# A change to a kernel

A Trainium2 kernel in raw Bass. Each change is traced through the code before it is run; then its result is given, and at the end why.

## The inputs

From the reference program:

~~~python
D_MODEL = 1024
BATCH = 1
SEQ = 512
DEPTH = 1
CHUNK = 64
Q_BLOCK = 128
POOL_WIDTH = D_MODEL // 2
POOL_WINDOWS = (2, 4, 8, 16)
N_POOL_GROUPS = len(POOL_WINDOWS)
POOL_GROUP = POOL_WIDTH // N_POOL_GROUPS
SB_HEAD_DIM = 64
SB_HEADS = (D_MODEL // 2) // SB_HEAD_DIM
SB_WIDTH = SB_HEADS * SB_HEAD_DIM
IN_WIDTH = POOL_WIDTH + 3 * SB_WIDTH
N_BRANCHES = 2
D_FF = 4 * D_MODEL
RMS_EPS = 1e-6
DEPTH_2 = 2
N_META = 16
N_A_LAYERS = DEPTH_2 // 2
N_B_LAYERS = DEPTH_2 - N_A_LAYERS
NORM_EPS = 1e-6
GDN_QK_HEADS = 8
GDN_V_HEADS = 16
GDN_DK = 128
GDN_DV = 128
GDN_CONV = 4
GDN_CHUNK = 64
GDN_QK_W = GDN_QK_HEADS * GDN_DK
GDN_V_W = GDN_V_HEADS * GDN_DV
GDN_CONV_W = 2 * GDN_QK_W + GDN_V_W
GDN_IN_W = GDN_CONV_W + GDN_V_W + 2 * GDN_V_HEADS
MLA_HEADS = 16
MLA_NOPE = 128
MLA_ROPE = 64
MLA_V = 128
MLA_Q_RANK = 256
MLA_KV_RANK = 128
MLA_QK = MLA_NOPE + MLA_ROPE
MLA_V_W = MLA_HEADS * MLA_V
MLA_IN_W = MLA_Q_RANK + MLA_V_W
ROPE_THETA = 10000.0
def setup_inputs(seed=0):
    out = dict(first_inputs(seed))
    for name, value in second_inputs(seed + 1).items():
        if name != "x":
            out[name + "_2"] = value
    return out
def setup_inputs(seed=0):
    import zlib
    import numpy as np
    out = dict(_drawn_inputs(seed))
    spreads = {}
    factors = {'pool_scale': 3.732,
     'b_gate': 8.0,
     'g_post_mix': 3.021,
     'g_pre_mlp': 3.278,
     'g_post_mlp': 3.426,
     'pre_norm_2': 2.696,
     'post_norm_2': 3.822,
     'gdn_out_norm_2': 5.064,
     'kv_norm_2': 5.725,
     'kv_latent_norm_2': 5.904,
     'mla_q_latent_norm_2': 8.0}
    for name, (base, spread) in spreads.items():
        noise = np.random.default_rng([zlib.crc32(name.encode()), seed]).standard_normal(out[name].shape)
        drawn = base * np.exp(spread * noise) if base else spread * noise
        out[name] = __import__('jax').numpy.asarray(drawn.astype(out[name].dtype))
    for name, factor in factors.items():
        out[name] = (out[name] * factor).astype(out[name].dtype)
    return out
~~~

## The kernel

This version passes the check below. Parts that the changes do not touch are left out, as marked.

~~~python
import concourse.bass as bass
import numpy as np
from concourse import mybir
from contextlib import ExitStack
F32 = mybir.dt.float32
FR = mybir.dt.float32r
BF16 = mybir.dt.bfloat16
ALU = mybir.AluOpType
ACT = mybir.ActivationFunctionType
AX = mybir.AxisListType
P = 128
D = 1024
KT = D // P
SEQ, META = 512, 16
T = META + SEQ
HALF = T // 2
# ... lines 17 to 19 left out
NG = 4
HG = 4
UNITS = tuple((2 * p + a, i) for p in range(2) for a, i in
              ((0, 0), (1, 2), (0, 1), (1, 3), (1, 0), (0, 2), (1, 1), (0, 3)))
CHUNKS = 5
LATER = CHUNKS - 1
# ... lines 26 to 32 left out
P_GDN = P_FF + 64
P_KV = P_GDN + 64
# ... lines 35 to 47 left out
BLK = 16
# ... lines 49 to 75 left out
def two(ap):
    return ap.rearrange("p (a b) -> p a b", a=2)
def build(nc, A, out):
    ctx = ExitStack()
    with ctx:
# ... lines 81 to 84 left out
        with nc.sbuf_tensor("y_late", [P, KT * T], FR) as late:
            YX = late[:].rearrange("p (h k t) -> p h k t", h=2, k=4)
        X = sb("x_res", KT * T)[:].rearrange("p (k t) -> p k t", k=KT)
        x_home = nc.dram_tensor("x_home", (P, KT, T), F32).ap()
# ... lines 89 to 93 left out
        def level_mask(l, n):
            at = mats[0:n, META_LEVELS, BLK * l:BLK * (l + 1)] if n == META else \
# ... lines 96 to 122 left out
        F = sb("work", 9408)
        with nc.sbuf_tensor("y_split", [P, 2 * KT * T], FR) as yt:
            Y = yt[:].rearrange("p (h k t) -> p h k t", h=2, k=KT)
# ... lines 126 to 132 left out
        PS = ctx.enter_context(nc.psum_tensor("ps", [P, 8, 512], F32))
        def acc2(b):
            return PS[:, b:b + 2, 0:HALF]
# ... lines 136 to 141 left out
        NK = norm_scratch(F, 4224, T)
# ... lines 143 to 173 left out
        accT = F[:, 0:KT * T].rearrange("p (k t) -> p k t", k=KT)
# ... lines 175 to 237 left out
        def sem(name):
            if name not in sems:
                sems[name] = ctx.enter_context(nc.semaphore(name))
            return sems[name]
        landed = [sem(f"landed{i}") for i in range(RING)]
        hi_ready = sem("hi_ready")
        lo_ready = sem("lo_ready")
        used = sem("panel_used")
        def mat(i, n=P):
            return mats[0:n, i, 0:n]
        def col(name, i=0, n=P):
            return cols[0:n, COL[name] + i:COL[name] + i + 1]
        def turn(p, i, length):
            return p if i is None else p + i * length
        def split_high(act, p, i=None, length=0):
            s = p % RING
            rounds = 16 * (p // RING + 1)
            act.wait_ge(landed[s], rounds if i is None else rounds + i * (16 * length // RING))
            if p >= RING:
                act.wait_ge(used, turn(p - RING + 1, i, length))
            act.activation(wsp[:, s, 0, :], raw[:, s, :], ACT.Copy).then_inc(hi_ready, 1)
# ... lines 259 to 263 left out
        def mm3(pe, o, wh, wl, xh, xl, start, stop):
            pe.matmul(o, wh, xh, start=start, stop=False)
            pe.matmul(o, wh, xl, start=False, stop=False)
            return pe.matmul(o, wl, xh, start=False, stop=stop)
        def mm3t(pe, b, wh, wl, x, k, start, stop):
            for a in range(2):
                c = slice(a * HALF, (a + 1) * HALF)
                last = mm3(pe, PS[:, b + a, 0:HALF], wh, wl, x[:, 0, k, c], x[:, 1, k, c], start, stop)
            return last
        def panel(p, kt):
            s = p % RING
            c = slice(kt * P, (kt + 1) * P)
            return wsp[:, s, 0, c], wsp[:, s, 1, c]
        def tile_512(pe, p, b, x, i=None, length=0, x_ready=None, signal=True):
# ... lines 278 to 283 left out
            last.then_inc(used, 1)
        def tile_T(pe, p, b, x, i=None, length=0, x_ready=None):
            pe.wait_ge(lo_ready, turn(p + 1, i, length))
            for kt in range(KT):
                if x_ready is not None:
                    pe.wait_ge(*split_ready(x_ready, kt + 1))
                last = mm3t(pe, b, *panel(p, kt), x, kt, kt == 0, kt == KT - 1)
            last.then_inc(used, 1)
        NORMS = ["n1", "nA", "n2", "nB", "n3", "nC", "n4", "nD"]
        SPLITS = ["n1", "n2", "n3", "n4", "n5"]
        SCALED = ["n1", "n3"]
        ADDS = ["nA", "nB", "nC", "nD"]
        ON_PE = ["n3", "n4"]
        ON_DVE = ["n1", "nA", "n2", "nB", "nC", "nD"]
        POOL_ADDS = (3, 5, 7)
        DVE_ADDS = (0, 1, 2, 4, 6)
        COUNTED = {"norm_sq": (NORMS, KT), "norm_ln": (NORMS, 1), "norm_rs": (NORMS, 1), "norm_acc": (ON_PE, KT),
                   "norm_sum": (ON_DVE, KT - 2), "norm_mean": (ON_DVE, 1), "norm_branch": (ADDS, KT),
                   "norm_added": (ADDS, len(DVE_ADDS)), "norm_added_pool": (ADDS, len(POOL_ADDS)),
# ... lines 303 to 309 stand in the diff
        def split_ready(tag, k):
            return sem("norm_lo"), nth("norm_lo", tag, k)
        def added(tag, k):
            if k in POOL_ADDS:
                return sem("norm_added_pool"), nth("norm_added_pool", tag, POOL_ADDS.index(k) + 1)
            return sem("norm_added"), nth("norm_added", tag, DVE_ADDS.index(k) + 1)
        def squares_read(tag, k):
            if tag in ON_PE:
                return sem("norm_acc"), nth("norm_acc", tag, k + 1)
            return sem("norm_sum"), nth("norm_sum", tag, max(1, k))
        def norm_square(act, tag, src, N, kt, ready=None):
            if ready is not None:
                act.wait_ge(*ready(kt))
            if kt >= 2:
                act.wait_ge(*squares_read(tag, kt - 2))
            act.activation(N["sq"][kt % 2], src(kt), ACT.Square).then_inc(sem("norm_sq"), 1)
        def norm_squares(act, tag, src, N, ready=None):
            for kt in range(KT):
                norm_square(act, tag, src, N, kt, ready)
        def norm_sum_step(dve, tag, N, kt):
            dve.wait_ge(sem("norm_sq"), nth("norm_sq", tag, kt + 1))
            if kt > 1:
                dve.wait_ge(*squares_read(tag, kt - 1))
            dve.tensor_tensor(N["sum"], N["sq"][0] if kt == 1 else N["sum"], N["sq"][kt % 2],
                              ALU.add).then_inc(sem("norm_sum"), 1)
        def norm_sum(dve, tag, N):
            for kt in range(1, KT - 1):
                norm_sum_step(dve, tag, N, kt)
        def norm_mean(pe, tag, N, wide, b=4, m=MEAN_D):
            if tag in ON_PE:
                for kt in range(KT):
                    pe.wait_ge(sem("norm_sq"), nth("norm_sq", tag, kt + 1))
                    for a in range(2 if wide else 1):
                        w = HALF if wide else SEQ
                        last = pe.matmul(PS[:, b + a, 0:w], mat(m), N["sq"][kt % 2][:, a * w:(a + 1) * w],
                                         start=kt == 0, stop=kt == KT - 1)
                    last.then_inc(sem("norm_acc"), 1)
                return
            pe.wait_ge(*squares_read(tag, KT - 2))
            parts = ((b, slice(0, HALF)), (b + 1, slice(HALF, T))) if wide else ((b, slice(0, SEQ)),)
            for bank_, r in parts:
                pe.matmul(PS[:, bank_, 0:r.stop - r.start], mat(m), N["sum"][:, r], start=True, stop=False,
                          skip_group_check=True)
            pe.wait_ge(sem("norm_sq"), nth("norm_sq", tag, KT))
            for bank_, r in parts:
                last = pe.matmul(PS[:, bank_, 0:r.stop - r.start], mat(m), N["sq"][(KT - 1) % 2][:, r],
                                 start=False, stop=True, skip_group_check=True)
            last.then_inc(sem("norm_mean"), 1)
        def norm_rsqrt(act, tag, N, wide, b=4, to=None):
            if tag in ON_PE:
                act.wait_ge(*squares_read(tag, KT - 1))
            else:
                act.wait_ge(sem("norm_mean"), nth("norm_mean", tag, 1))
            src = acc2(b) if wide else PS[:, b, :]
            dst = two(N["rs"]) if wide else N["rs"]
            act.activation(dst, src, ACT.Ln, bias=col("eps")).then_inc(sem("norm_ln"), 1)
            act.wait_ge(sem("norm_ln"), nth("norm_ln", tag, 1))
            act.activation(N["rs"] if to is None else to, N["rs"], ACT.Exp, scale=-0.5).then_inc(sem("norm_rs"), 1)
        def norm_apply(dve, tag, src, gain, N, lo_at, need=None):
            dve.wait_ge(sem("norm_rs"), nth("norm_rs", need or tag, 1))
# ... lines 370 to 373 left out
                    dve.scalar_tensor_tensor(out=N["tmp"][kt % 2], in0=src(kt), scalar=col(gain, kt),
                                             in1=N["rs"], op0=ALU.mult, op1=ALU.mult)\
                       .then_inc(sem("norm_scaled"), 1)
                if kt:
                    dve.wait_ge(sem("norm_hi"), nth("norm_hi", tag, kt))
                    dve.tensor_tensor(lo_at(1, kt - 1), N["tmp"][(kt - 1) % 2],
                                      lo_at(0, kt - 1).bitcast(F32), ALU.subtract)\
                       .then_inc(sem("norm_lo"), 1)
# ... lines 382 to 384 left out
                act.activation(at(0, kt), N["tmp"][kt % 2], ACT.Copy).then_inc(sem("norm_hi"), 1)
        def norm_add(dve, tag, src, gain, N, c, rs):
            dve.wait_ge(sem("norm_rs"), nth("norm_rs", tag, 1))
# ... lines 388 to 390 left out
                dve.scalar_tensor_tensor(out=N["tmp"][kt % 2], in0=src(kt), scalar=col(gain, kt),
                                         in1=rs, op0=ALU.mult, op1=ALU.mult)\
                   .then_inc(sem("norm_branch"), 1)
                if kt in DVE_ADDS:
                    dve.wait_ge(sem("norm_branch"), nth("norm_branch", tag, kt + 1))
                    dve.tensor_tensor(X[:, kt, c], X[:, kt, c], N["tmp"][kt % 2], ALU.add)\
                       .then_inc(sem("norm_added"), 1)
            dve.wait_ge(*added(tag, KT - 1))
        def gained_high(act, tag, kt, dst, src, gain, ready=None):
            if ready is not None:
                act.wait_ge(*ready)
            act.activation(dst, src, ACT.Copy, scale=col(gain, kt)).then_inc(sem("norm_hi"), 1)
        def gained_low(dve, tag, kt, dst, src, gain, hi):
            dve.wait_ge(sem("norm_hi"), nth("norm_hi", tag, kt + 1))
            dve.scalar_tensor_tensor(out=dst, in0=src, scalar=col(gain, kt), in1=hi.bitcast(F32),
                                     op0=ALU.mult, op1=ALU.subtract).then_inc(sem("norm_lo"), 1)
        def norm_add_odd(pool, tag, N, c):
            for kt in POOL_ADDS:
                pool.wait_ge(sem("norm_branch"), nth("norm_branch", tag, kt + 1))
                pool.tensor_tensor(X[:, kt, c], X[:, kt, c], N["tmp"][1], ALU.add)\
                    .then_inc(sem("norm_added_pool"), 1)
        REAL, ALL = slice(META, T), slice(0, T)
# ... lines 413 to 437 left out
        def sigmoid(act, count, buf, out_ap):
            act.wait_ge(sem("sig_min"), count)
            act.activation(buf, buf, ACT.Ln, bias=1.0).then_inc(sem("sig_ln"), 1)
            act.wait_ge(sem("sig_ln"), count)
            act.activation(out_ap, buf, ACT.Exp, scale=-1.0).then_inc(sem("sigmoid"), 1)
# ... lines 443 to 445 left out
        def joined(ap, l, odd):
            if len(ap.shape) == 2:
                return ap.rearrange("p (q two b) -> p q two b", two=2, b=2 ** l)[:, :, odd, :]
            return ap.rearrange("p h (q two b) -> p h q two b", two=2, b=2 ** l)[:, :, :, odd, :]
        def gst(i, n, k):
            return i * n + k
        TAIL_HALVES = (slice(0, SEQ // 2), slice(SEQ // 2, SEQ))
# ... lines 453 to 459 stand in the diff
            return sem("norm_sq"), nth("norm_sq", "nD", KT * h + k + 1)
        def tail_sum(h, k):
            return sem("norm_sum"), nth("norm_sum", "nD", (KT - 2) * h + max(1, k))
        def tail_mean(h):
            return sem("norm_mean"), nth("norm_mean", "nD", h + 1)
        def tail_root(name, h):
            return sem(name), nth(name, "nD", h + 1)
        def tail_branch(h, k):
            return sem("norm_branch"), nth("norm_branch", "nD", KT * h + k + 1)
        def tail_done(h, k):
            if k in POOL_ADDS:
                return sem("norm_added_pool"), nth("norm_added_pool", "nD", len(POOL_ADDS) * h + POOL_ADDS.index(k) + 1)
            return sem("norm_added"), nth("norm_added", "nD", len(DVE_ADDS) * h + DVE_ADDS.index(k) + 1)
        MIX_HALVES = (slice(0, SEQ // 2), slice(SEQ // 2, SEQ))
        MIX_WHOLE = 4
        MIX_BANKS = (4, 5, 6, 7, 0, 1, 2, 3)
        def mix_tokens(h):
            return slice(META + MIX_HALVES[h].start, META + MIX_HALVES[h].stop)
# ... lines 478 to 482 left out
            return sem("norm_sq"), nth("norm_sq", "nA", j + 1 if j < MIX_WHOLE else j + 4 * h + 1)
        def mix_sum(h, j):
            return sem("norm_sum"), nth("norm_sum", "nA", j if j < MIX_WHOLE else j + 3 * h)
        def mix_mean(h):
            return sem("norm_mean"), nth("norm_mean", "nA", h + 1)
        def mix_root(name, h):
            return sem(name), nth(name, "nA", h + 1)
        def mix_branch(h, k):
            return sem("norm_branch"), nth("norm_branch", "nA", KT * h + k + 1)
        def mix_added(h, k):
            if k in POOL_ADDS:
                return sem("norm_added_pool"), nth("norm_added_pool", "nA", len(POOL_ADDS) * h + POOL_ADDS.index(k) + 1)
            return sem("norm_added"), nth("norm_added", "nA", len(DVE_ADDS) * h + DVE_ADDS.index(k) + 1)
        def mix_high(h, k):
            return sem("norm_hi"), nth("norm_hi", "n2", KT * h + k + 1)
        def mix_low(h, k):
            return sem("norm_lo"), nth("norm_lo", "n2", KT * h + k + 1)
        def two_passes(g, c):
            return g > 0 and 0 < c < LATER
        def square_high(g, c):
            whole = sum(CHUNKS + sum(two_passes(b, d) for d in range(CHUNKS)) for b in range(g))
            return sem("g_sqo"), whole + sum(1 + two_passes(g, d) for d in range(c + 1))
# ... lines 505 to 510 stand in the diff
        @block.sync
        def _(sp):
            for q in range(4):
                sp.dma_start(X[:, 2 * q:2 * q + 2, META:T], A["x"][:, 2 * q:2 * q + 2, :]).then_inc(x_part(q), 16)
            sp.dma_start(cols[:, :], A["cols"]).then_inc(sem("consts_in"), 16)
            sp.dma_start(mats[:, 0:NEG_TRIL_16, :], A["mats"][:, 0:NEG_TRIL_16, :]).then_inc(sem("consts_in"), 16)
# ... lines 517 to 520 left out
            sp.dma_start(X[:, :, 0:META], A["meta"]).then_inc(sem("late_in"), 16)
# ... lines 522 to 525 left out
            def refill(p, i=None, length=0):
                sp.wait_ge(lo_ready, turn(p + 1, i, length))
# ... lines 528 to 594 left out
        def _(pool):
# ... lines 596 to 604 left out
                    pool.tensor_tensor(X[:, k, c], X[:, k, c], N1["tmp"][1][:, MIX_HALVES[h]], ALU.add)\
                        .then_inc(sem("norm_added_pool"), 1)
# ... lines 607 to 619 left out
            def gdn_group(g, first):
# ... lines 621 to 624 left out
                def eliminate(k):
                    n = BLK - 1 - k
                    tmp = lane_tmp[:, 0:n * k].rearrange("p (i j) -> p i j", j=k)
# ... lines 628 to 666 left out
                    pool.wait_ge(sem("z_lo"), gst(g, 4, 0))
# ... lines 668 to 674 left out
                pool.tensor_tensor(TN[0][0:META, :, 0:META],
                                   mats[0:META, IDENT:IDENT + 1, 0:META].to_broadcast([META, HG, META]),
                                   C0[0][0:META, :, 0:META], ALU.subtract).then_inc(sem("g_t0"), 1)
                for k in range(3, NM):
                    mask(k)
                pool.wait_ge(sem("g_t16"), gst(g, LATER, LATER))
                low(8)
                for c in range(CHUNKS):
                    attend_mask(c)
                for j in range(9, 12 if first else 16):
                    low(j)
# ... lines 686 to 692 stand in the diff
            def mla_group(g, first):
                for j in range(MLA_FIRST if first else 12):
                    p, i, length = mla_panel(j, g)
                    split_low(pool, p + AHEAD, i, length)
            mla_loop(pool, mla_group)
            for p in range(PANELS - 4 + AHEAD, PANELS):
                split_low(pool, p)
            for h, r in enumerate(TAIL_HALVES):
                for k in POOL_ADDS:
                    pool.wait_ge(*tail_branch(h, k))
                    pool.tensor_tensor(X[:, k, real(r)], X[:, k, real(r)], N2r["tmp"][1][:, r], ALU.add)\
                        .then_inc(sem("norm_added_pool"), 1)
        @block.scalar
        def _(act):
            act.preload_act_table_set("natural_log_exp_and_others")
            norm_squares(act, "n1", lambda k: X[:, k, REAL], N1, ready=lambda k: (x_part(k // 2), 16))
            act.wait_ge(sem("consts_in"), 32)
            act.activation(ones_r[:, 0, :], mats[:, NEG_TRI, :], ACT.Copy).then_inc(sem("const_act"), 1)
# ... lines 711 to 820 left out
                act.activation(N1["sq"][j % 2][:, r], mixf[:, j, r], ACT.Square).then_inc(sem("norm_sq"), 1)
# ... lines 822 to 825 left out
                   .then_inc(sem("norm_ln"), 1)
                act.wait_ge(*mix_root("norm_ln", h))
                act.activation(N1["rs"][:, r], N1["rs"][:, r], ACT.Exp, scale=-0.5).then_inc(sem("norm_rs"), 1)
# ... lines 829 to 832 left out
                   .then_inc(sem("norm_hi"), 1)
# ... lines 834 to 923 left out
            def gdn_group(g, first):
# ... lines 925 to 946 left out
                    act.activation(two(l2r[t % 2]), acc2(6), ACT.Ln, bias=col("eps")).then_inc(sem("l2_ln"), 1)
                    act.wait_ge(sem("l2_ln"), c)
                    act.activation(l2r[t % 2], l2r[t % 2], ACT.Exp, scale=-0.5).then_inc(sem("l2_rs"), 1)
                def decays(c):
# ... lines 951 to 955 left out
                    for h in range(HG):
                        act.activation(e[:, h, :], PS[0:n, DECAY_BANK[c], h * P:h * P + n], ACT.Abs,
                                       scale=1.0 if c else -1.0,
                                       bias=smg[0:n, 2, c, h:h + 1]).then_inc(sem("g_eabs"), 1)
# ... lines 960 to 1050 left out
                def norm_o(c):
                    n = tokens(c)[1]
                    at = gst(g, CHUNKS, c + 1)
# ... lines 1054 to 1056 left out
                    act.activation(RO[:, :, 0:n], bank(2, n), ACT.Ln, bias=col("eps"),
                                   scale=-1.0 / P if two_passes(g, c) else 1.0).then_inc(sem("g_oln"), 1)
# ... lines 1059 to 1072 left out
                for c in range(CHUNKS):
                    n = tokens(c)[1]
                    at = gst(g, CHUNKS, c + 1)
# ... lines 1076 to 1090 left out
                    act.wait_ge(sem("g_o"), at)
                    act.activation(SQO[:, :, 0:n], bank(4, n), ACT.Square).then_inc(sem("g_sqo"), 1)
                    if two_passes(g, c):
                        count = square_high(g, c)[1]
                        act.wait_ge(sem("g_sqo"), count - 1)
                        act.wait_ge(sem("g_store"), at - 1)
                        act.activation(sq_hi[:, :, 0:n], SQO[:, :, 0:n], ACT.Copy).then_inc(sem("g_sqo"), 1)
                    if c < 4:
                        sigmoid_z(c)
                norm_o(CHUNKS - 1)
                if first:
                    act.wait_ge(sem("x_moved"), 32)
                else:
                    p, i, length = gdn_panel(15, g)
                    act.wait_ge(used, turn(p + 1, i, length))
# ... lines 1106 to 1133 stand in the diff
            act.activation(NK["sq"][0], rt[1], ACT.Square).then_inc(sem("lat_act"), 1)
            split_high(act, P_KV + 4)
            act.wait_ge(sem("lat_pe"), 1)
            act.activation(two(rt[0]), acc2(0), ACT.Ln, bias=col("eps")).then_inc(sem("lat_act"), 1)
            act.wait_ge(sem("lat_act"), 2)
            act.activation(rt[0], rt[0], ACT.Exp, scale=-0.5).then_inc(sem("lat_act"), 1)
            act.wait_ge(sem("lat_dve"), 6)
            act.activation(qsq[0], qlat[0], ACT.Square).then_inc(sem("lat_act"), 1)
            act.wait_ge(sem("lat_dve"), 7)
            act.activation(ckv[:, 0, :], rt[1], ACT.Copy).then_inc(sem("lat_act"), 1)
            act.activation(gate_rs, NK["rs"][:, META:T], ACT.Copy).then_inc(sem("lat_act"), 1)
            split_high(act, P_KV + 5)
            act.wait_ge(sem("lat_dve"), 9)
            act.activation(qsq[1], qlat[1], ACT.Square).then_inc(sem("lat_act"), 1)
            act.wait_ge(sem("lat_pe"), 2)
            act.activation(qrs, PS[:, 3, :], ACT.Ln, bias=col("eps")).then_inc(sem("lat_act"), 1)
            act.wait_ge(sem("lat_act"), 8)
            act.activation(qrs, qrs, ACT.Exp, scale=-0.5).then_inc(sem("lat_act"), 1)
# ... lines 1152 to 1226 left out
                act.activation(N2r["sq"][k % 2][:, r], accT[:, k, real(r)], ACT.Square).then_inc(sem("norm_sq"), 1)
# ... lines 1228 to 1230 left out
                act.activation(N2r["rs"][:, r], PS[:, 0, r], ACT.Ln, bias=col("eps")).then_inc(sem("norm_ln"), 1)
                act.wait_ge(*tail_root("norm_ln", h))
                act.activation(tail_rs(h), N2r["rs"][:, r], ACT.Exp, scale=-0.5).then_inc(sem("norm_rs"), 1)
# ... lines 1234 to 1241 left out
        def _(dve):
# ... lines 1243 to 1355 left out
                    dve.wait_ge(sem("out_half"), j - MIX_WHOLE + 1)
# ... lines 1357 to 1360 left out
            def sum_mix(h, j):
                r = slice(0, SEQ) if j < MIX_WHOLE else MIX_HALVES[h]
                total = N1["sum"][:, r]
# ... lines 1364 to 1366 left out
                dve.tensor_tensor(total, N1["sq"][0][:, r] if j == 1 else total, N1["sq"][j % 2][:, r], ALU.add)\
                   .then_inc(sem("norm_sum"), 1)
# ... lines 1369 to 1373 left out
                dve.scalar_tensor_tensor(out=N1["tmp"][k % 2][:, r], in0=mixf[:, k, r], scalar=col("g_post_mix", k),
                                         in1=N1["rs"][:, r], op0=ALU.mult, op1=ALU.mult)\
                   .then_inc(sem("norm_branch"), 1)
                if k in DVE_ADDS:
                    dve.wait_ge(*mix_branch(h, k))
                    dve.tensor_tensor(X[:, k, c], X[:, k, c], N1["tmp"][k % 2][:, r], ALU.add)\
                       .then_inc(sem("norm_added"), 1)
# ... lines 1381 to 1385 left out
                   .then_inc(sem("norm_lo"), 1)
# ... lines 1387 to 1420 left out
            dve.wait_ge(sem("norm_rs"), nth("norm_rs", "n2", 1))
# ... lines 1422 to 1428 left out
                    dve.scalar_tensor_tensor(out=relu[b], in0=PS[:, m % 4, :], scalar=0.0, in1=N1["rs"],
                                             op0=ALU.max, op1=ALU.mult).then_inc(sem("ff_relu"), 1)
# ... lines 1431 to 1445 left out
            dve.memset(tiny[:, 8:9], 0.0).then_inc(sem("g_add"), 8)
# ... lines 1447 to 1478 left out
            def gdn_group(g, first):
# ... lines 1480 to 1514 left out
                def gram(b, c):
                    if c == 0:
                        return PS[0:META, b, 0:2 * P].rearrange("p (h n) -> p h n", h=2)[:, :, 0:META]
                    at = 2 * P * ((c - 1) % 2)
# ... lines 1519 to 1678 left out
                       .then_inc(sem("z_lo"), 1)
# ... lines 1680 to 1685 left out
                        dve.wait_ge(sem("out_half"), 4 + gst(g, 4, m // 2 + 1 - 4))
                    dve.wait_ge(sem("g_add"), gst(g, 8, m + 1 - 8))
                    dve.tensor_tensor(two(accT[:, m, :]), two(accT[:, m, :]), acc2(6), ALU.add)\
                       .then_inc(sem("g_add"), 1)
                def square_low(c):
                    n = tokens(c)[1]
                    at = gst(g, CHUNKS, c + 1)
# ... lines 1693 to 1696 left out
                for c in range(CHUNKS):
                    o, n = tokens(c)
                    at, later = gst(g, CHUNKS, c + 1), gst(g, LATER, c)
# ... lines 1700 to 1740 left out
                    if c < LATER:
                        dve.wait_ge(sem("g_su"), gst(g, LATER, c + 1))
                        if c:
                            dve.wait_ge(sem("g_s1"), gst(g, LATER - 1, c))
                            dve.tensor_tensor(S, SD, bank(5, P, P), ALU.add).then_inc(sem("g_s"), 1)
# ... lines 1746 to 1753 left out
                gate_y(1, LATER)
                gate_y(2, LATER)
                add_out(7)
                low_y(0)
                gate_y(3, LATER)
                low_y(1)
# ... lines 1760 to 1795 stand in the diff
            dve.wait_ge(used, P_KV + 2)
            dve.wait_ge(sem("norm_rs"), nth("norm_rs", "n4", 1))
            dve.tensor_tensor(two(rt[1]), acc2(0), two(NK["rs"]), ALU.mult).then_inc(sem("lat_dve"), 1)
            low_in(6)
            low_in(7)
            dve.wait_ge(sem("rows_moved"), 16 + 64 * NG + 16)
            dve.tensor_tensor(two(rk[0]), acc2(2), two(rope[:, 0, :]), ALU.mult).then_inc(sem("lat_dve"), 1)
            for a, b in ROTATED:
                last = dve.tensor_tensor(two(rk[1][b, :]), PS[a, 2:4, 0:HALF], two(rope[a, 1, :]), ALU.mult)
            last.then_inc(sem("lat_dve"), 1)
            dve.wait_ge(sem("lat_dve"), 3)
            dve.tensor_tensor(rk[0], rk[0], rk[1], ALU.add).then_inc(sem("lat_dve"), 1)
            dve.wait_ge(sem("lat_dve"), 4)
            dve.tensor_tensor(krope, rk[0], NK["rs"], ALU.mult).then_inc(sem("lat_dve"), 1)
            def scaled_latent(t):
                dve.wait_ge(used, P_KV + 2 + t + 1)
                dve.tensor_tensor(qlat[t], PS[:, 6 + t, :], NK["rs"][:, META:T], ALU.mult).then_inc(sem("lat_dve"), 1)
# ... lines 1813 to 1831 left out
                   .then_inc(sem("z_lo"), 1)
            def mla_group(g, first):
# ... lines 1834 to 1841 left out
                for q in range(2):
# ... lines 1843 to 1853 left out
                    dve.tensor_tensor(QR[:, q, :], rq[0], rq[1], ALU.add)\
# ... lines 1855 to 1862 left out
                def gate_y(t):
                    dve.wait_ge(sem("z_silu"), gst(g, 4, 16 + t + 1))
                    dve.wait_ge(sem("m_oev"), gst(g, 16, UNITS.index((t, 3 if t % 2 == 0 else 1)) + 1))
                    dve.tensor_tensor(mz[t], QN[:, t, :], mz[t], ALU.mult).then_inc(sem("z_y"), 1)
                def add_out(m):
# ... lines 1868 to 1874 stand in the diff
                for u in range(17):
                    if u < 16:
                        b, i, at = u % 2, UNITS[u][1], gst(g, 16, u + 1)
                        dve.wait_ge(sem("m_s"), at)
                        s_ap = PS[:, 4 + 2 * b, 0:META + P * (i + 1)] if i < 3 else acc2(4 + 2 * b)
                        dve.tensor_reduce(tiny[:, 4 + b:5 + b], s_ap, AX.X if i < 3 else AX.XY, ALU.max)\
                           .then_inc(sem("m_mx"), 1)
                        dve.wait_ge(sem("m_mx"), at)
# ... lines 1883 to 1886 left out
                    if u in (1, 3, 4, 5) and not first:
                        t = (1, 3, 4, 5).index(u)
# ... lines 1889 to 1926 left out
            def tail_sum_step(h, k):
                r = TAIL_HALVES[h]
                total = N2r["sum"][:, r]
# ... lines 1930 to 1932 left out
                dve.tensor_tensor(total, N2r["sq"][0][:, r] if k == 1 else total, N2r["sq"][k % 2][:, r],
                                  ALU.add).then_inc(sem("norm_sum"), 1)
            def tail_norm(h, k):
                r = TAIL_HALVES[h]
                c, tmp = real(r), N2r["tmp"][k % 2][:, r]
# ... lines 1938 to 1962 left out
        def _(pe):
# ... lines 1964 to 2090 left out
            def mean_mix(h):
# ... lines 2092 to 2094 left out
                pe.matmul(PS[:, b, 0:SEQ // 2], mat(MEAN_D), N1["sum"][:, r], start=True, stop=False,
                          skip_group_check=True)
                pe.wait_ge(*mix_sq(h, KT - 1))
                pe.matmul(PS[:, b, 0:SEQ // 2], mat(MEAN_D), N1["sq"][(KT - 1) % 2][:, r], start=False, stop=True,
                          skip_group_check=True).then_inc(sem("norm_mean"), 1)
# ... lines 2100 to 2189 left out
            def gdn_group(g, first):
                def ready(j):
# ... lines 2192 to 2218 left out
                def grams(b, c, t):
                    o, n = tokens(c)
                    for q in range(2):
                        if c == 0:
                            dst = PS[0:n, 4, (t + q) * P:(t + q) * P + n]
                        else:
                            at = (2 * ((c - 1) % 2) + q) * P
# ... lines 2226 to 2448 left out
                def norm_o(c):
                    n = tokens(c)[1]
                    at = gst(g, CHUNKS, c + 1)
# ... lines 2452 to 2454 left out
                    total = PS[:, 2, :].rearrange("p (h n) -> p h n", h=HG)[:, :, 0:n]
# ... lines 2456 to 2478 left out
                for c in range(CHUNKS):
                    o, n = tokens(c)
                    at, later = gst(g, CHUNKS, c + 1), gst(g, LATER, c)
# ... lines 2482 to 2517 left out
                    if c:
                        pe.wait_ge(sem("g_qd"), later)
                        pe.wait_ge(sem("g_store"), at - 1)
                        for h in range(HG):
                            pe.matmul(quads(4, h, P, n), S[:, h, :], QD[:, h, 0:n], start=h == 0, stop=False,
                                      skip_group_check=True)
                    pe.wait_ge(sem("g_vns"), at)
# ... lines 2525 to 2533 left out
                    for h in range(HG):
                        last = pe.matmul(quads(4, h, P, n), VN[0:n, h, :], AT[c][0:n, h, 0:n],
                                         start=c == 0, stop=True, skip_group_check=True)
                    last.then_inc(sem("g_o"), 1)
                out_tile(6, 2)
                norm_o(CHUNKS - 1)
                out_tile(7)
# ... lines 2541 to 2571 stand in the diff
            for a in range(2):
                last = pe.matmul(PS[:, a, 0:HALF], mat(MEAN_128), NK["sq"][0][:, a * HALF:(a + 1) * HALF],
                                 start=True, stop=True)
            last.then_inc(sem("lat_pe"), 1)
            tile_512(pe, P_KV + 3, 7, HS)
            pe.wait_ge(sem("lat_act"), 7)
            pe.wait_ge(sem("lat_dve"), 5)
            for t in range(2):
                last = pe.matmul(PS[:, 3, :], mat(MEAN_256), qsq[t], start=t == 0, stop=t == 1)
            last.then_inc(sem("lat_pe"), 1)
            pe.wait_ge(sem("lat_dve"), 9)
            def mla_group(g, first):
                def panel_split(j):
                    p, i, length = mla_panel(j, g)
                    pe.wait_ge(lo_ready, turn(p + 1, i, length))
                def part(j, kt):
                    return panel(mla_panel(j, g)[0], kt)
                def fill_z(t, half):
# ... lines 2590 to 2728 left out
            def tail_average(h):
# ... lines 2730 to 2733 left out
                pe.matmul(PS[:, 0, r], mat(MEAN_D), N2r["sq"][(KT - 1) % 2][:, r], start=False, stop=True,
                          skip_group_check=True).then_inc(sem("norm_mean"), 1)
# ... lines 2736 to 2742 left out
def host_layout(inp):
# ... lines 2744 to 2807 left out
    order = [t for g in range(NG) for t in (8 + 2 * g, 9 + 2 * g, 2 * g, 2 * g + 1,
# ... lines 2809 to 2843 left out
~~~

## The check

Each version is built for the chip and then run in the instruction-level simulator with its race detector on. The run must end, and the outputs must be finite and agree with the reference within bounds. A version can fail by a data race, a semaphore race, a deadlock, NaN or inf, wrong values, a read of memory that it has not written, or a refusal by the build. The simulator fills memory that was never written with NaN and refuses most reads of bytes that still belong to an earlier tile. The race detector takes semaphore waits and drains, with what follows from them, as order. Queue order serves between TensorE's matmuls and transposes, except in the row-tile case below; on another engine it does not order a compute instruction's write after an earlier compute instruction's read, whatever the distance. It also counts as data races, when nothing orders them, two engines on one PSUM bank and 32-partition quadrant, reads included; two matmuls from different row tiles of one tiling mode into one bank and quadrant; and two Pool instructions in which different Q7 cores both read or both write the same 16 partitions, the cores being counted from each operand's start partition. A wait on an engine's compute instruction covers its earlier compute instructions. Most reads of SBUF or PSUM bytes last written under another tensor's name are refused, padding included.

## Change 1, to the kernel above

~~~diff
--- before.py
+++ after.py
@@ -303,7 +303,11 @@
                    "norm_hi": (SPLITS, KT), "norm_lo": (SPLITS, KT), "norm_scaled": (SCALED, KT)}
         MORE = {("norm_sq", "nA"): 4, ("norm_sum", "nA"): 3, ("norm_mean", "nA"): 1, ("norm_ln", "nA"): 1,
                 ("norm_rs", "nA"): 1, ("norm_branch", "nA"): KT, ("norm_added", "nA"): len(DVE_ADDS),
-                ("norm_added_pool", "nA"): len(POOL_ADDS), ("norm_hi", "n2"): KT, ("norm_lo", "n2"): KT}
+                ("norm_added_pool", "nA"): len(POOL_ADDS), ("norm_hi", "n2"): KT, ("norm_lo", "n2"): KT,
+                ("norm_sq", "nC"): 4, ("norm_sum", "nC"): 3, ("norm_mean", "nC"): 1, ("norm_ln", "nC"): 1,
+                ("norm_rs", "nC"): 1, ("norm_branch", "nC"): KT, ("norm_added", "nC"): len(DVE_ADDS),
+                ("norm_added_pool", "nC"): len(POOL_ADDS), ("norm_sq", "n4"): KT, ("norm_acc", "n4"): KT,
+                ("norm_hi", "n4"): KT, ("norm_lo", "n4"): KT}
         def nth(name, tag, k):
             tags, per = COUNTED[name]
             return sum(per + MORE.get((name, t), 0) for t in tags[:tags.index(tag)]) + k
@@ -453,7 +457,7 @@
         def real(r):
             return slice(META + r.start, META + r.stop)
         def tail_out(h, m):
-            return sem("out_half"), 4 + 4 * NG + 4 * (NG - 1) + KT * h + m + 1
+            return sem("out_half"), 8 + 4 * NG + 4 * (NG - 1) + KT * h + m + 1
         def tail_added(h, m):
             return sem("m_add"), 8 * NG + KT * h + m + 1
         def tail_sq(h, k):
@@ -505,6 +509,40 @@
         def square_low_ready(g, c):
             return sem("g_sq_lo"), sum(two_passes(b, d) for b in range(g + 1) for d in range(CHUNKS)
                                        if b < g or d <= c)
+        SUM_HALVES = (slice(0, HALF), slice(HALF, T))
+        SUM_WHOLE = 4
+        def sum_cols(h, j):
+            return slice(0, T) if j < SUM_WHOLE else SUM_HALVES[h]
+        def sum_bank(h, j):
+            return PS[:, j - SUM_WHOLE + (0 if h else 4), 0:HALF]
+        def sum_tile(h, j):
+            if j % 2 and (j < SUM_WHOLE or h):
+                return used, P_KV - 4 + j // 2 + 1
+            order = (0, 2) if j < SUM_WHOLE else ()
+            at = order.index(j) if order else 2 + (j - SUM_WHOLE if not h else 4 + (j - SUM_WHOLE) // 2)
+            return sem("out_half"), 4 + 4 * (NG - 1) + at + 1
+        def sum_added(h, j):
+            return sem("g_add"), 8 * NG + (j + 1 if j < SUM_WHOLE else j + 4 * h + 1)
+        def sum_sq(h, j):
+            return sem("norm_sq"), nth("norm_sq", "nC", j + 1 if j < SUM_WHOLE else j + 4 * h + 1)
+        def sum_summed(h, j):
+            return sem("norm_sum"), nth("norm_sum", "nC", j if j < SUM_WHOLE else j + 3 * h)
+        def sum_root(name, h):
+            return sem(name), nth(name, "nC", h + 1)
+        def sum_branch(h, k):
+            return sem("norm_branch"), nth("norm_branch", "nC", KT * h + k + 1)
+        def sum_done(h, k):
+            if k in POOL_ADDS:
+                return sem("norm_added_pool"), nth("norm_added_pool", "nC", len(POOL_ADDS) * h + POOL_ADDS.index(k) + 1)
+            return sem("norm_added"), nth("norm_added", "nC", len(DVE_ADDS) * h + DVE_ADDS.index(k) + 1)
+        def kv_high(h, k):
+            return sem("norm_hi"), nth("norm_hi", "n4", KT * h + k + 1)
+        def kv_low(h, k):
+            return sem("norm_lo"), nth("norm_lo", "n4", KT * h + k + 1)
+        def kv_sq(h, k):
+            return sem("norm_sq"), nth("norm_sq", "n4", KT * h + k + 1)
+        def kv_summed(h, k):
+            return sem("norm_acc"), nth("norm_acc", "n4", KT * h + k + 1)
         def x_part(q):
             return sem("x_moved") if q == 3 else sem(f"x_in{q}")
         block = ctx.enter_context(nc.Block())
@@ -686,7 +724,12 @@
             gdn_groups(gdn_group)
             for t in range(4):
                 split_low(pool, P_KV - 4 + AHEAD + t)
-            norm_add_odd(pool, "nC", NK, ALL)
+            for h in range(2):
+                c = SUM_HALVES[h]
+                for k in POOL_ADDS:
+                    pool.wait_ge(*sum_branch(h, k))
+                    pool.tensor_tensor(X[:, k, c], X[:, k, c], NK["tmp"][1][:, c], ALU.add)\
+                        .then_inc(sem("norm_added_pool"), 1)
             pool.memset(F[:, 0:KT * T], 0.0).then_inc(sem("acc_zero"), 1)
             for p in range(P_KV + AHEAD, P_MLA + AHEAD):
                 split_low(pool, p)
@@ -1106,28 +1149,64 @@
                 for t in range(4):
                     high_y(t)
             gdn_groups(gdn_group)
-            def square_out(k):
-                norm_square(act, "nC", lambda m: accT[:, m, :], NK, k, lambda m: (sem("g_add"), 8 * NG + m + 1))
+            def square_out(h, j):
+                c = sum_cols(h, j)
+                act.wait_ge(*sum_added(h, j))
+                if j >= 2:
+                    act.wait_ge(*sum_summed(h, max(1, j - 2)))
+                act.activation(NK["sq"][j % 2][:, c], accT[:, j, c], ACT.Square).then_inc(sem("norm_sq"), 1)
+            def root_out(h):
+                c = SUM_HALVES[h]
+                act.wait_ge(sem("norm_mean"), nth("norm_mean", "nC", h + 1))
+                act.activation(NK["rs"][:, c], PS[:, 4 + h, 0:HALF], ACT.Ln, bias=col("eps")).then_inc(sem("norm_ln"), 1)
+                act.wait_ge(*sum_root("norm_ln", h))
+                act.activation(NK["rs"][:, c], NK["rs"][:, c], ACT.Exp, scale=-0.5).then_inc(sem("norm_rs"), 1)
+            def high_kv(h, k):
+                c = SUM_HALVES[h]
+                act.wait_ge(*sum_done(h, k))
+                act.activation(Y[:, 0, k, c], X[:, k, c], ACT.Copy, scale=col("kv_norm", k)).then_inc(sem("norm_hi"), 1)
+            def square_kv(h, k):
+                c = SUM_HALVES[h]
+                act.wait_ge(*sum_done(h, k))
+                if k >= 2:
+                    act.wait_ge(*kv_summed(h, k - 2))
+                act.activation(NK["sq"][k % 2][:, c], X[:, k, c], ACT.Square).then_inc(sem("norm_sq"), 1)
             split_high(act, P_KV - 2)
             split_high(act, P_KV - 1)
-            for k in range(6):
-                square_out(k)
-                if k in (1, 3):
-                    split_high(act, P_KV + k // 2)
+            for j in range(SUM_WHOLE):
+                square_out(0, j)
+                if j in (1, 3):
+                    split_high(act, P_KV + j // 2)
+            for j in range(SUM_WHOLE, KT):
+                square_out(0, j)
+            act.wait_ge(*sum_tile(0, KT - 1))
+            act.dma_start(X[:, 0:2, SUM_HALVES[0]], x_home[:, 0:2, SUM_HALVES[0]]).then_inc(sem("x_in0"), 16)
+            act.dma_start(X[:, 2:KT, SUM_HALVES[0]], x_home[:, 2:KT, SUM_HALVES[0]]).then_inc(sem("x_in1"), 16)
+            square_out(1, 4)
+            root_out(0)
+            square_out(1, 5)
+            square_out(1, 6)
             act.wait_ge(used, P_KV)
-            act.dma_start(X[:, 0:2, :], x_home[:, 0:2, :]).then_inc(sem("x_in0"), 16)
-            act.dma_start(X[:, 2:KT, :], x_home[:, 2:KT, :]).then_inc(sem("x_in1"), 16)
-            square_out(6)
-            square_out(7)
-            norm_rsqrt(act, "nC", NK, True)
+            act.dma_start(X[:, :, SUM_HALVES[1]], x_home[:, :, SUM_HALVES[1]]).then_inc(sem("x_in2"), 16)
+            square_out(1, 7)
+            high_kv(0, 0)
+            square_kv(0, 0)
+            high_kv(0, 1)
+            square_kv(0, 1)
+            root_out(1)
             act.wait_ge(sem("g_gr2"), LATER * NG)
             act.dma_start(rope, A["rope"]).then_inc(sem("rows_moved"), 16)
-            split_high(act, P_KV + 2)
+            for k in range(2, KT):
+                high_kv(0, k)
+                square_kv(0, k)
+                if k == 4:
+                    split_high(act, P_KV + 2)
             for k in range(KT):
-                gained_high(act, "n4", k, Y[:, 0, k, :], X[:, k, :], "kv_norm", ready=added("nC", k))
-                norm_square(act, "n4", lambda m: X[:, m, :], NK, k)
+                high_kv(1, k)
+                square_kv(1, k)
             for k in range(KT):
                 gained_high(act, "n5", k, HS[:, 0, k, REAL], X[:, k, REAL], "pre_norm_1")
+            act.wait_ge(*kv_summed(1, KT - 1))
             norm_rsqrt(act, "n4", NK, True, b=6)
             split_high(act, P_KV + 3)
             act.wait_ge(sem("lat_dve"), 1)
@@ -1760,36 +1839,66 @@
                 low_y(2)
                 low_y(3)
             gdn_groups(gdn_group)
-            for m in range(8):
-                if m % 2:
-                    dve.wait_ge(used, P_KV - 4 + m // 2 + 1)
-                else:
-                    dve.wait_ge(sem("out_half"), 4 + 4 * (NG - 1) + m // 2 + 1)
-                dve.wait_ge(sem("g_add"), 8 * (NG - 1) + m + 1)
-                dve.tensor_tensor(two(accT[:, m, :]), two(accT[:, m, :]), acc2(2 * (m % 2)), ALU.add)\
-                   .then_inc(sem("g_add"), 1)
-                if m >= 2:
-                    norm_sum_step(dve, "nC", NK, m - 1)
-            def low_kv(k):
-                gained_low(dve, "n4", k, Y[:, 1, k, :], X[:, k, :], "kv_norm", Y[:, 0, k, :])
+            def take_out(h, j):
+                c = sum_cols(h, j)
+                dve.wait_ge(*sum_tile(h, j))
+                if j < SUM_WHOLE or not h:
+                    dve.wait_ge(sem("g_add"), 8 * (NG - 1) + j + 1)
+                a, b = (two(accT[:, j, :]), acc2(2 * (j % 2))) if j < SUM_WHOLE else (accT[:, j, c], sum_bank(h, j))
+                dve.tensor_tensor(a, a, b, ALU.add).then_inc(sem("g_add"), 1)
+            def sum_out(h, j):
+                c = sum_cols(h, j)
+                total = NK["sum"][:, c]
+                dve.wait_ge(*sum_sq(h, j))
+                if j > 1:
+                    dve.wait_ge(*sum_summed(h, j - 1))
+                dve.tensor_tensor(total, NK["sq"][0][:, c] if j == 1 else total, NK["sq"][j % 2][:, c], ALU.add)\
+                   .then_inc(sem("norm_sum"), 1)
+            def add_layer(h, k):
+                c = SUM_HALVES[h]
+                dve.wait_ge(*sum_root("norm_rs", h))
+                if k >= 2:
+                    dve.wait_ge(*sum_done(h, k - 2))
+                dve.scalar_tensor_tensor(out=NK["tmp"][k % 2][:, c], in0=accT[:, k, c], scalar=col("post_norm_0", k),
+                                         in1=NK["rs"][:, c], op0=ALU.mult, op1=ALU.mult)\
+                   .then_inc(sem("norm_branch"), 1)
+                if k in DVE_ADDS:
+                    dve.wait_ge(sem("x_in2" if h else "x_in1" if k > 1 else "x_in0"), 32)
+                    dve.wait_ge(*sum_branch(h, k))
+                    dve.tensor_tensor(X[:, k, c], X[:, k, c], NK["tmp"][k % 2][:, c], ALU.add)\
+                       .then_inc(sem("norm_added"), 1)
+            def low_kv(h, k):
+                c = SUM_HALVES[h]
+                dve.wait_ge(*kv_high(h, k))
+                dve.scalar_tensor_tensor(out=Y[:, 1, k, c], in0=X[:, k, c], scalar=col("kv_norm", k),
+                                         in1=Y[:, 0, k, c].bitcast(F32), op0=ALU.mult, op1=ALU.subtract)\
+                   .then_inc(sem("norm_lo"), 1)
             def low_in(k):
                 gained_low(dve, "n5", k, HS[:, 1, k, REAL], X[:, k, REAL], "pre_norm_1", HS[:, 0, k, REAL])
-            dve.wait_ge(sem("norm_rs"), nth("norm_rs", "nC", 1))
+            for j in range(KT):
+                take_out(0, j)
+                if j >= 2:
+                    sum_out(0, j - 1)
+            take_out(1, 4)
+            take_out(1, 5)
+            sum_out(1, 4)
+            add_layer(0, 0)
+            take_out(1, 6)
+            sum_out(1, 5)
+            add_layer(0, 1)
+            take_out(1, 7)
+            sum_out(1, 6)
+            low_kv(0, 0)
+            for k in range(2, KT):
+                add_layer(0, k)
+                low_kv(0, k - 1)
+            low_kv(0, KT - 1)
             for k in range(KT):
+                add_layer(1, k)
                 if k >= 2:
-                    dve.wait_ge(*added("nC", k - 2))
-                dve.scalar_tensor_tensor(out=NK["tmp"][k % 2], in0=accT[:, k, :], scalar=col("post_norm_0", k),
-                                         in1=NK["rs"], op0=ALU.mult, op1=ALU.mult)\
-                   .then_inc(sem("norm_branch"), 1)
-                if k in DVE_ADDS:
-                    dve.wait_ge(sem("x_in1" if k > 1 else "x_in0"), 32)
-                    dve.wait_ge(sem("norm_branch"), nth("norm_branch", "nC", k + 1))
-                    dve.tensor_tensor(X[:, k, :], X[:, k, :], NK["tmp"][k % 2], ALU.add).then_inc(sem("norm_added"), 1)
-                if k % 2:
-                    if k > 1:
-                        low_kv(k - 2)
-                    low_kv(k - 1)
-            low_kv(KT - 1)
+                    low_kv(1, k - 2)
+            low_kv(1, KT - 2)
+            low_kv(1, KT - 1)
             dve.memset(tiny[:, 8:9], 0.0).then_inc(sem("m_add"), 8)
             for k in range(6):
                 low_in(k)
@@ -1868,7 +1977,7 @@
                     if m % 2:
                         panel_used(7 + m // 2)
                     else:
-                        dve.wait_ge(sem("out_half"), gst(g, 4, 4 + 4 * NG + m // 2 + 1 - 4))
+                        dve.wait_ge(sem("out_half"), gst(g, 4, 8 + 4 * NG + m // 2 + 1 - 4))
                     dve.wait_ge(sem("m_add"), gst(g, 8, m + 1 - 8))
                     dve.tensor_tensor(accT[:, m, REAL], accT[:, m, REAL], PS[:, FILL[m % 2], :], ALU.add)\
                        .then_inc(sem("m_add"), 1)
@@ -2541,31 +2650,54 @@
             gdn_groups(gdn_group)
             pe.wait_ge(sem("g_vb"), CHUNKS * NG)
             pe.wait_ge(sem("g_oln"), CHUNKS * NG)
-            for t in range(4):
-                pe.wait_ge(lo_ready, P_KV - 4 + t + 1)
-                for half in range(2):
-                    m = 2 * t + half
-                    if m >= 2:
-                        pe.wait_ge(sem("g_add"), 8 * NG + m - 1)
-                    for kt in range(4):
-                        if m == 0:
-                            pe.wait_ge(sem("z_lo"), 4 * NG - 4 + kt + 1)
-                        last = mm3t(pe, 2 * half, *panel(P_KV - 4 + t, 4 * half + kt), YX, kt, kt == 0, kt == 3)
-                    last.then_inc(used if half else sem("out_half"), 1)
-            norm_mean(pe, "nC", NK, True)
+            def sum_product(h, j):
+                pe.wait_ge(lo_ready, P_KV - 4 + j // 2 + 1)
+                if 2 <= j < SUM_WHOLE:
+                    pe.wait_ge(*sum_added(0, j - 2))
+                if h:
+                    pe.wait_ge(*sum_added(0, 2 + (j - SUM_WHOLE) // 2))
+                for kt in range(4):
+                    if j == 0:
+                        pe.wait_ge(sem("z_lo"), 4 * NG - 4 + kt + 1)
+                    w = panel(P_KV - 4 + j // 2, 4 * (j % 2) + kt)
+                    if j < SUM_WHOLE:
+                        last = mm3t(pe, 2 * (j % 2), *w, YX, kt, kt == 0, kt == 3)
+                    else:
+                        c = SUM_HALVES[h]
+                        last = mm3(pe, sum_bank(h, j), *w, YX[:, 0, kt, c], YX[:, 1, kt, c], kt == 0, kt == 3)
+                last.then_inc(sum_tile(h, j)[0], 1)
+            def mean_out(h):
+                c, o = SUM_HALVES[h], PS[:, 4 + h, 0:HALF]
+                pe.wait_ge(*sum_added(0, SUM_WHOLE + h))
+                pe.wait_ge(*sum_summed(h, KT - 2))
+                pe.matmul(o, mat(MEAN_D), NK["sum"][:, c], start=True, stop=False, skip_group_check=True)
+                pe.wait_ge(*sum_sq(h, KT - 1))
+                pe.matmul(o, mat(MEAN_D), NK["sq"][(KT - 1) % 2][:, c], start=False, stop=True,
+                          skip_group_check=True).then_inc(sem("norm_mean"), 1)
+            for j in range(KT):
+                sum_product(0, j)
+            sum_product(1, 4)
+            sum_product(1, 5)
+            mean_out(0)
+            sum_product(1, 6)
+            sum_product(1, 7)
             pe.wait_ge(lo_ready, P_KV + 2)
-            pe.wait_ge(sem("norm_rs"), nth("norm_rs", "nC", 1))
-            for kt in range(KT):
-                pe.wait_ge(*split_ready("n4", kt + 1))
-                for t in range(2):
-                    last = mm3t(pe, 2 * t, *panel(P_KV + t, kt), Y, kt, kt == 0, kt == KT - 1)
-                    if kt == KT - 1:
-                        last.then_inc(used, 1)
-                pe.wait_ge(sem("norm_sq"), nth("norm_sq", "n4", kt + 1))
-                for a in range(2):
-                    last = pe.matmul(PS[:, 6 + a, 0:HALF], mat(MEAN_D), NK["sq"][kt % 2][:, a * HALF:(a + 1) * HALF],
-                                     start=kt == 0, stop=kt == KT - 1)
-                last.then_inc(sem("norm_acc"), 1)
+            for h in range(2):
+                c = SUM_HALVES[h]
+                for kt in range(KT):
+                    pe.wait_ge(*kv_low(h, kt))
+                    if kt == 0:
+                        pe.wait_ge(*sum_added(1, SUM_WHOLE + 2 + h))
+                    for t in range(2):
+                        last = mm3(pe, PS[:, 2 * t + h, 0:HALF], *panel(P_KV + t, kt), Y[:, 0, kt, c], Y[:, 1, kt, c],
+                                   kt == 0, kt == KT - 1)
+                        if h and kt == KT - 1:
+                            last.then_inc(used, 1)
+                    pe.wait_ge(*kv_sq(h, kt))
+                    pe.matmul(PS[:, 6 + h, 0:HALF], mat(MEAN_D), NK["sq"][kt % 2][:, c],
+                              start=kt == 0, stop=kt == KT - 1).then_inc(sem("norm_acc"), 1)
+                    if not h and kt == 0:
+                        mean_out(1)
             pe.wait_ge(sem("norm_ln"), nth("norm_ln", "n4", 1))
             tile_512(pe, P_KV + 2, 6, HS, x_ready="n5")
             pe.wait_ge(sem("lat_act"), 1)
~~~

### Trace

1. Hunks in order.
- `MORE` gains entries for nC (squares, sums, mean, ln, rs, branch, added) and for n4 (sq, acc, hi, lo).
- `tail_out` base moves from 4 to 8 on `out_half`.
- New helpers: `SUM_HALVES` (0:264, 264:528), `sum_bank`, `sum_tile`, and counters for `g_add`, `norm_*`.
- Pool: nC adds per half on `NK["tmp"][1]`.
- Act: squares, roots, kv highs and squares per half; three reload DMAs on `x_in0/1/2`; `split_high(P_KV + 2)` moves into the half-0 loop.
- DVE: `take_out`, `sum_out`, `add_layer`, `low_kv` per half.
- MLA `out_half` wait base rises by 4.
- PE: `sum_product`, `mean_out`, kv products per half in banks 0–7.

2. Do the signals of the product tiles match `sum_tile`? `used` is incremented at (0,1), (0,3), (1,5), (1,7). The waits are P_KV-3, P_KV-2, P_KV-1 and P_KV, in that issue order. `out_half` starts at 4+12=16. It rises at (0,0)=17, (0,2)=18, (0,4)=19, (0,5)=20, (0,6)=21, (0,7)=22, (1,4)=23, (1,6)=24. The formula gives 16+0+1=17, then 16+2+3+1=22 for (0,7), 16+6+1=23 for (1,4) and 24 for (1,6). The phase now ends at 24 = 8+4·NG. The first MLA add that waits (g=1, m=0) asks for 4+8+16+1-4=25, and the tail base moves by the same 4.

3. Norm counters. Squares: (0,0..3)=1..4, (0,4..7)=5..8, (1,4..7)=9..12; the total of 12 is KT+4. Sums: (0,1..6)=1..6, (1,4..6)=7..9, which is 6+3. Branches are 16, DVE adds 10, Pool adds 6; mean, ln and rs are 2 each. For n4, hi, lo, sq and acc are 16 each, issued as half 0 then half 1 on every engine. `low_kv` order on DVE is (0,0), (0,1..6), (0,7), (1,0..5), (1,6), (1,7), which agrees. `norm_rsqrt(act, "n4", …)` by itself waits only for acc 8 of 16. Would it read banks 6 and 7 too early? The added `act.wait_ge(*kv_summed(1, KT - 1))` stands in front and demands 16.

4. PSUM reuse. Whole tiles use banks 0/1 and 2/3; (0,2) waits `sum_added(0, 0)` and (0,3) waits `sum_added(0, 1)`. Tiles (0,4..7) take banks 4..7 with no new wait. Who last read those? The DVE read bank 6/7 in `add_out(7)` before `low_y(0)`, and PE's first tile waits `z_lo` up to 4·NG, whose increments are on DVE, so earlier DVE reads are covered. Act's Square of bank 4 precedes the final `g_oln`, which PE waits for. Some GDN readers are left out, but no printed one escapes these waits.

5. Half 1: (1,4),(1,5) in banks 0,1 wait `sum_added(0, 2)`; (1,6),(1,7) in banks 2,3 wait `sum_added(0, 3)`. `mean_out(0)` writes bank 4 after `sum_added(0, 4)`, and `mean_out(1)` writes bank 5 after `sum_added(0, 5)`. The kv products of half 0 write banks 0, 2 and 6 after `sum_added(1, 6)`; DVE's later read is bank 3. Half 1 writes 1, 3 and 7 after `sum_added(1, 7)`. Act reads only bank 4 or 5 in `root_out`. Per the Trainium skill's PSUM page, a different bank does not collide, so no pair remains.

6. X reload. `y_late` is released before `x_res` is allocated, and the later reload suggests they share bytes. With the same [k,t] pitch, X rows 0..3 would overlay YX highs and 4..7 lows. Does the early reload hit bytes PE still needs? It waits `sum_tile(0, KT - 1)`, 22, so all whole and half-0 products are complete. Products (1,4..7) read columns 264:528, while the DMA writes 0:264. The half-1 reload waits `used` P_KV, the last product. Nothing is read under the wrong name, since each column range switches owner only after its last YX read.

7. Reload waits. `x_in0`, `x_in1` and `x_in2` each hold 16 from the first load, and each gets one more 16, so 32 means this DMA has fully landed. Pool has no x wait of its own at k=3. Its `sum_branch(h, 3)` comes after DVE issued k=2, where DVE waited `x_in1` (or `x_in2`). That closes it for 5 and 7 too.

8. Scratch reuse. (1,4) writes `sq[0]` half 1, last read by sum 2: `sum_summed(1, 2)`=2. (1,5) waits 3, (1,6) waits 7, (1,7) waits 8. `square_kv(0, 0)` overwrites `sq[0]` half 0, read by `sum_out(0, 6)`; `sum_done(0, 0)` is a later DVE increment. `square_kv(0, 1)` overwrites `sq[1]` half 0, read by `mean_out(0)`; act already passed `norm_mean` in `root_out(0)`. `square_kv(1, 1)` is protected likewise by `root_out(1)`. From k=2, `kv_summed(h, k - 2)` serves.

9. DVE against itself. `sum_out(1, 4)` reads half 1 of `sum` written by sum 3 and waits 3. `tmp[k % 2]` is rewritten after `sum_done(h, k - 2)`, with halves disjoint. `add_layer` reads accT that DVE wrote: `norm_rs` follows the mean, which follows `sum_sq(h, 7)`, which follows `sum_added(h, 7)`. `take_out(1, j)` omits the `g_add` wait, but `take_out(0, j)` on the same queue had it. Pool's accT memset follows `sum_branch(1, 7)`, behind every accT square and branch read.

10. Deadlock around `mean_out(1)`. PE holds it behind `kv_low(0, 0)` and `kv_sq(0, 0)`. DVE reaches `low_kv(0, 0)` after `take_out(1, 7)` and `sum_out(1, 6)`, which need `used` P_KV and square (1,6). Act reaches `high_kv(0, 0)` after square (1,7), needing `take_out(1, 7)` and sum (1,5), both earlier on DVE. Act then needs `sum_done(0, 1)`, also before `take_out(1, 7)`. `add_layer(0, 0)` needs `mean_out(0)`, which needs sums and squares from the half-0 loop. No cycle.

11. The moved `split_high(P_KV + 2)` now follows `high_kv(0, 3)`, which needs Pool's add. Does Pool first demand that high? Its pre-add splits end at P_KV-1+AHEAD. AHEAD is left out. Act begins after GDN at P_KV-2, and Pool at P_KV-4+AHEAD; the same starting panel would mean 2, so Pool ends at P_KV+1, already split at j=3. This is plausible but not printed. The slot itself needs earlier panels' `used`, which has passed P_KV.

12. Operands. `take_out` adds [P,264] to [P,264] with one PSUM input, Pool touches only SBUF, and matmul outputs of 264 fp32 fit one bank. `high_kv` writes Y after `used` P_KV, behind all GDN reads by PE.

13. Weighing: every counter, bank and half-buffer traced closes. The riskiest new access is the half-0 reload over live YX, closed by `act.wait_ge(*sum_tile(0, KT - 1))` with disjoint columns. The remaining doubt is AHEAD and unprinted waits on nC or `out_half`. The forecast is a pass.

Verdict before the run: it passes the check (chance of passing: 86 in 100).

### Result

The version passed the check. It also gave the right result on a Trainium2 chip.

## Why change 1 passed

A near version deadlocked:

~~~text
DeadlockException: Deadlock detected!
simulate(): machine quiescent with 19 timeline(s) still parked — deadlock:
  core 0 I-16716: parked on SemWait { wait: SyncWait { sync_type: semaphore, id: 220, ant_name: Some("norm_lo"), wait_mode: sem_ge_imm, wait_value: Some(33), wait_reg: None }, receive_overhead_ns: 12 }
  core 0 I-18299: parked on SemWait { wait: SyncWait { sync_type: semaphore, id: 105, ant_name: Some("lo_ready"), wait_mode: sem_ge_reg, wait_value: None, wait_reg: Some("SP_tmp_363") }, receive_overhead_ns: 0 }
[cut]
~~~

From that version to this one:

~~~diff
--- before.py
+++ after.py
@@ -1193,6 +1193,6 @@
             square_kv(0, 0)
             high_kv(0, 1)
+            square_kv(0, 1)
             root_out(1)
-            square_kv(0, 1)
             act.wait_ge(sem("g_gr2"), LATER * NG)
             act.dma_start(rope, A["rope"]).then_inc(sem("rows_moved"), 16)
@@ -1887,7 +1887,7 @@
             sum_out(1, 5)
             add_layer(0, 1)
-            low_kv(0, 0)
             take_out(1, 7)
             sum_out(1, 6)
+            low_kv(0, 0)
             for k in range(2, KT):
                 add_layer(0, k)
@@ -2697,5 +2697,5 @@
                     pe.matmul(PS[:, 6 + h, 0:HALF], mat(MEAN_D), NK["sq"][kt % 2][:, c],
                               start=kt == 0, stop=kt == KT - 1).then_inc(sem("norm_acc"), 1)
-                    if not h and kt == 1:
+                    if not h and kt == 0:
                         mean_out(1)
             pe.wait_ge(sem("norm_ln"), nth("norm_ln", "n4", 1))
~~~

The easiest place to break is the interleave of three in-order queues around `take_out(1, 7)`. Act issues `square_out(1, 7)` before `high_kv(0, 0)`, and that square waits `g_add` for 32+12 = 44, which only `take_out(1, 7)` raises. DVE's `low_kv(0, 0)` waits `norm_hi` 33 from `high_kv(0, 0)`. This version is kept right by placing `low_kv(0, 0)` after `take_out(1, 7)` and `sum_out(1, 6)`.

The near version has `low_kv(0, 0)` first, so DVE waits for Act while Act waits for an instruction behind DVE's wait. Its message shows `norm_lo` awaited at 33. With 8+16+8 = 32 counts before n4, that is `kv_low(0, 0)`, likely PE's wait at `kt == 0`. The `lo_ready` waiter is likely SP's `refill`, held downstream.

The near version's lines hold a second cycle, not run alone. PE at `kt == 1` waits `kv_sq(0, 1)`. Act issues that square after `root_out(1)`, which waits for `mean_out(1)`, placed after that wait on PE. Here `mean_out(1)` follows `kt == 0`, whose only kv square is `square_kv(0, 0)`, issued before `root_out(1)`; `square_kv(0, 1)` also precedes the root. The rule comes from the code's waits and each engine's program order.

The trace in hindsight. The forecast was right. Step 10 decided it: it put `low_kv(0, 0)` after `take_out(1, 7)` and walked `mean_out(1)` behind `kv_low(0, 0)` and `kv_sq(0, 0)`. It did not spell out that `square_kv(0, 0)` stands ahead of `root_out(1)` on Act, which rules out the second cycle. Step 13 named the X reload as the riskiest access, while the near version broke in the queue order of step 10. Step 6 inferred the overlay of `late` and `X` from the order of their allocations. Step 11 guessed `AHEAD` as 2, and step 4 left some GDN readers unseen. The simulator pass settles for the checker that none of these raised a race or a deadlock; the correct chip result is a separate run.

To carry over. When a phase is split into interleaved halves across in-order engines, write each engine's issue order side by side and check that no wait depends on an instruction queued behind another wait that in turn depends, directly or through further waits, on an instruction queued behind the first, as with `low_kv(0, 0)` and `take_out(1, 7)`, or `kv_sq` and `mean_out(1)`.
